# A change to a kernel

A Trainium2 kernel in raw Bass. Each change is traced through the code before it is run; then its result is given, and at the end why.

## The inputs

From the reference program:

~~~python
D_MODEL = 1024
BATCH = 1
SEQ = 1024
DEPTH = 1
CONV_CH = D_MODEL
CONV_WIDTH = 31
HEAD_DIM = 128
HEADS_PER_GROUP = 4
ATTN_GROUPS = ((128, 1), (512, 4), (2048, 16))
N_GROUPS = len(ATTN_GROUPS)
N_ATTN_HEADS = HEADS_PER_GROUP * N_GROUPS
ATTN_WIDTH = N_ATTN_HEADS * HEAD_DIM
ATTN_OUT_WIDTH = HEADS_PER_GROUP * HEAD_DIM
BLOCK = 128
D_FF = 2816
EPS = 1e-6
IN_WIDTH = 2 * CONV_CH + 3 * ATTN_WIDTH + 2 * D_MODEL
kernel_name = "hybrid_conformer_dilated_attn_block"
_drawn_inputs = setup_inputs
def setup_inputs(seed: int = 0) -> dict:
    key = jax.random.key(seed)
    ks = jax.random.split(key, 24)
    def w(k, shape, fan_in):
        return jax.random.normal(k, shape, jnp.float32) * (fan_in ** -0.5)
    def gain(k, shape):
        return 1.0 + 0.02 * jax.random.normal(k, shape, jnp.float32)
    def small(k, shape):
        return 0.02 * jax.random.normal(k, shape, jnp.float32)
    Lr = DEPTH
    return {
        "x": jax.random.normal(ks[0], (BATCH, SEQ, D_MODEL), jnp.float32),
        "ffn1_norm": gain(ks[1], (Lr, D_MODEL)),
        "ffn1_w_gate": w(ks[2], (Lr, D_MODEL, D_FF), D_MODEL),
        "ffn1_w_up": w(ks[3], (Lr, D_MODEL, D_FF), D_MODEL),
        "ffn1_w_down": w(ks[4], (Lr, D_FF, D_MODEL), D_FF),
        "mix_norm": gain(ks[5], (Lr, D_MODEL)),
        "w_in": w(ks[6], (Lr, D_MODEL, IN_WIDTH), D_MODEL),
        "conv_dw_kernel": w(ks[7], (Lr, CONV_WIDTH, CONV_CH), CONV_WIDTH),
        "conv_dw_bias": small(ks[8], (Lr, CONV_CH)),
        "conv_ln_gain": gain(ks[9], (Lr, CONV_CH)),
        "conv_ln_bias": small(ks[10], (Lr, CONV_CH)),
        "conv_w_out": w(ks[11], (Lr, CONV_CH, D_MODEL), CONV_CH),
        "attn_w_out": w(ks[12], (Lr, ATTN_OUT_WIDTH, D_MODEL), ATTN_OUT_WIDTH),
        "w_o": w(ks[13], (Lr, D_MODEL, D_MODEL), D_MODEL),
        "ffn2_norm": gain(ks[14], (Lr, D_MODEL)),
        "ffn2_w_gate": w(ks[15], (Lr, D_MODEL, D_FF), D_MODEL),
        "ffn2_w_up": w(ks[16], (Lr, D_MODEL, D_FF), D_MODEL),
        "ffn2_w_down": w(ks[17], (Lr, D_FF, D_MODEL), D_FF),
        "final_norm": gain(ks[18], (D_MODEL,)),
    }
def setup_inputs(seed=0):
    import zlib
    import numpy as np
    out = dict(_drawn_inputs(seed))
    spreads = {}
    factors = {'ffn1_norm': 6.014,
     'mix_norm': 6.257,
     'conv_dw_bias': 34.26,
     'conv_ln_gain': 172.755,
     'conv_ln_bias': 177.68,
     'ffn2_norm': 28.902,
     'final_norm': 24.284}
    for name, (base, spread) in spreads.items():
        noise = np.random.default_rng([zlib.crc32(name.encode()), seed]).standard_normal(out[name].shape)
        drawn = base * np.exp(spread * noise) if base else spread * noise
        out[name] = __import__('jax').numpy.asarray(drawn.astype(out[name].dtype))
    for name, factor in factors.items():
        out[name] = (out[name] * factor).astype(out[name].dtype)
    return out
~~~

## The kernel

This version passes the check below. Parts that the changes do not touch are left out, as marked.

~~~python
from contextlib import ExitStack
import numpy as np
import concourse.bass as bass
from concourse import mybir
F32 = mybir.dt.float32
F32R = mybir.dt.float32r
ALU = mybir.AluOpType
ACT = mybir.ActivationFunctionType
AXX = mybir.AxisListType.X
P = 128
SEQ = 1024
D_MODEL = 1024
KT = D_MODEL // P
HALF = 512
D_FF = 2816
CHUNKS = D_FF // (2 * P)
TAPS = 31
PAD = TAPS - 1
ZROW = PAD + SEQ
SLOTS = 4
GROUPS = 3
DILATION = (1, 4, 16)
SCALE = float(P) ** -0.5
EPS = 1e-6
MASKED = 1e30
NBLK = SEQ // P
PAIRS = NBLK // 2
FFN_SLABS = 6 * CHUNKS
A_SLABS = 2 * KT
B_UNITS = 22
SLAB_A = FFN_SLABS
SLAB_B = SLAB_A + A_SLABS
SLAB_C = SLAB_B + 2 * B_UNITS
SLAB_D = SLAB_C + KT
SLAB_E = SLAB_D + 4
SLAB_F = SLAB_E + KT
SLAB_G = SLAB_F + KT
N_SLABS = SLAB_G + FFN_SLABS
V_NORM1, V_MIX, V_NORM2, V_FINAL, V_LNG, V_LNB, V_DWB = range(0, 56, 8)
V_TAPS = 56
N_VEC = V_TAPS + KT * TAPS
C_IDENT, C_MEAN = 0, P
N_CONST = 2 * P
N_SLOPES = SLOTS * GROUPS
N_DIST = 512 + 256
def build_block(nc, w_slabs, x_in, vecs, consts, slopes_in, dists, out):
    x_kept = nc.dram_tensor("x_kept", (KT, P, SEQ), F32, kind="Internal").ap()
    o_kept = nc.dram_tensor("o_kept", (SLOTS, GROUPS, P, SEQ), F32, kind="Internal").ap()
    factors_kept = nc.dram_tensor("factors_kept", (SLOTS, GROUPS, SEQ), F32, kind="Internal").ap()
    gates_kept = nc.dram_tensor("gates_kept", (2 * KT, P, SEQ), F32, kind="Internal").ap()
    with ExitStack() as ctx:
        def alloc(name, shape, dt=F32, scope=ctx):
            return scope.enter_context(nc.sbuf_tensor(name, shape, dt))
        def sem(name):
            return ctx.enter_context(nc.semaphore(name))
        raw = alloc("raw", [P, 2, 1024])
        w_hi = [alloc(f"w_hi{i}", [P, 1024], F32R) for i in range(2)]
        w_lo = [alloc(f"w_lo{i}", [P, 1024], F32R) for i in range(2)]
# ... lines 59 to 61 left out
        acc = alloc("acc", [P, SEQ])
        gbuf = alloc("gbuf", [P, 2, HALF])
        hid = alloc("hid", [P, 2, HALF])
        vec = alloc("vec", [P, N_VEC])
        const = alloc("const", [P, N_CONST])
# ... lines 67 to 70 left out
        with ExitStack() as mixer:
            zbuf = alloc("zbuf", [P, KT + 1, ZROW], scope=mixer)
            slopes = alloc("slopes", [P, N_SLOPES], scope=mixer)
            m_stat = alloc("m_stat", [P, SLOTS, GROUPS, NBLK], scope=mixer)
            d_stat = alloc("d_stat", [P, SLOTS, GROUPS, NBLK], scope=mixer)
            with ExitStack() as attention:
                dist = alloc("dist", [P, N_DIST], scope=attention)
# ... lines 78 to 85 left out
            with ExitStack() as ahead:
                o_ahead = []
                for name in ("a_hi", "a_lo"):
                    alloc(f"slots_0_1_of_{name}", [P, 2, SEQ], scope=ahead)
                    o_ahead.append(alloc(f"o_under_{name}", [P, 4, HALF], scope=ahead))
            with ExitStack() as merging:
                a_hi = alloc("a_hi", [P, SLOTS, SEQ], F32R, scope=merging)
                a_lo = alloc("a_lo", [P, SLOTS, SEQ], F32R, scope=merging)
                m_rows = alloc("m_rows", [P, GROUPS, SEQ], scope=merging)
                d_rows = alloc("d_rows", [P, GROUPS, SEQ], scope=merging)
                y_mean = alloc("y_mean", [P, SEQ], scope=merging)
        x_t = alloc("x_t", [P, KT, SEQ])
        with ExitStack() as ffn:
            f_hi = alloc("f_hi", [P, 2, SEQ], F32R, scope=ffn)
            f_lo = alloc("f_lo", [P, 2, SEQ], F32R, scope=ffn)
        with ExitStack() as mixed:
            alloc("gap", [P, KT * (ZROW - SEQ) + 16], scope=mixed)
            mx_hi = alloc("mx_hi", [P, KT, SEQ], F32R, scope=mixed)
            mx_lo = alloc("mx_lo", [P, KT, SEQ], F32R, scope=mixed)
        dist_full = dist[:, 0:512]
        dist_diag = dist[:, 512:768].rearrange("p (a k) -> p a k", a=2)
        o_after = d_rows[:, :, :].rearrange("p g (r t) -> p r g t", r=2)
        factor_back = m_rows[:, :, :].rearrange("p g (r t) -> p r g t", r=2)
        y_square = zbuf[:, KT, 0:SEQ].rearrange("p (h t) -> p h t", h=2)
        ps = ctx.enter_context(nc.psum_tensor("ps", [P, 8, HALF], F32))
        def bank(b):
            return ps[:, b, :]
        slab_loaded = [sem(f"slab_loaded{i}") for i in range(2)]
        slab_rounded, slab_split, slab_used = sem("slab_rounded"), sem("slab_split"), sem("slab_used")
        one_made = sem("one_made")
        vec_loaded, const_loaded, slopes_loaded, dist_loaded = (
            sem("vec_loaded"), sem("const_loaded"), sem("slopes_loaded"), sem("dist_loaded"))
        x_loaded = [[sem(f"x_loaded{d}_{h}") for h in range(2)] for d in range(KT)]
        x_back = [sem(f"x_back{d}") for d in range(KT)]
        x_stored = sem("x_stored")
        gate_ready, gate_scaled, gate_act, gate_weighted = (
            sem("gate_ready"), sem("gate_scaled"), sem("gate_act"), sem("gate_weighted"))
        up_ready, gated, f_rounded, f_ready = (
            sem("up_ready"), sem("gated"), sem("f_rounded"), sem("f_ready"))
        down_ready, down_added = sem("down_ready"), sem("down_added")
        prep_scaled, prep_rounded, prep_ready = sem("prep_scaled"), sem("prep_rounded"), sem("prep_ready")
        squared, square_added = sem("squared"), sem("square_added")
        mean_ready, mean_shifted, root_ready, rstd_ready = (
            sem("mean_ready"), sem("mean_shifted"), sem("root_ready"), sem("rstd_ready"))
        conv_step, ysum_added = sem("conv_step"), sem("ysum_added")
        proj_ready, proj_used = sem("proj_ready"), sem("proj_used")
        side_act = sem("side_act")
        side_stored = [sem(f"side_stored{h}") for h in range(2)]
        scores_ready, s_made, max_made, max_negated = (
            sem("scores_ready"), sem("s_made"), sem("max_made"), sem("max_negated"))
        p_ready, pt_turned, pt_ready = sem("p_ready"), sem("pt_turned"), sem("pt_ready")
        o_ready, o_saved, o_stored = sem("o_ready"), sem("o_saved"), sem("o_stored")
        v_turned, v_ready = sem("v_turned"), sem("v_ready")
        rows_turned, rows_ready, row_step, weights_ready = (
            sem("rows_turned"), sem("rows_ready"), sem("row_step"), sem("weights_ready"))
        exp_ready = sem("exp_ready")
        mean_saved = sem("mean_saved")
        ymean_ready, centred, ysquared, ysquare_added = (
            sem("ymean_ready"), sem("centred"), sem("ysquared"), sem("ysquare_added"))
        factors_stored, factor_used, merge_step = sem("factors_stored"), sem("factor_used"), sem("merge_step")
        factor_loaded = [sem(f"factor_loaded{i}") for i in range(2)]
# ... lines 147 to 151 left out
        ya_ready, ya_used = sem("ya_ready"), sem("ya_used")
        yc_ready, yc_gated, mixed_made, mx_rounded, mx_ready = (
            sem("yc_ready"), sem("yc_gated"), sem("mixed_made"), sem("mx_rounded"), sem("mx_ready"))
        wo_ready, wo_added = sem("wo_ready"), sem("wo_added")
        final_made, out_stored = sem("final_made"), sem("out_stored")
        rstd_spread = sem("rstd_spread")
        def tokens(h):
            return slice(h * HALF, (h + 1) * HALF)
        def down_tile(i):
            return 4 * (i // 8) + i % 4, i // 4 % 2
        def tile_major(i):
            return i // 2, i % 2
        def o_back(n):
            return o_ahead[n][:, 0:GROUPS] if n < 2 else o_after[:, n % 2]
        def half_major(i):
            return i % KT, i // KT
        def split_natural(ap, dil, h):
            return ap.rearrange("p (i r) -> p r i", r=dil) if dil > 1 else ap
        def split_permuted(ap, dil, h):
            if dil == 1:
                return ap[:, tokens(h)]
            n = HALF // dil
            return ap.rearrange("p (r i) -> p r i", r=dil)[:, :, h * n:(h + 1) * n]
        def pair_in_natural(ap, dil, j):
            if dil == 1:
                return ap[:, 2 * P * j:2 * P * (j + 1)]
            n = 2 * P * dil // SEQ
            v = ap.rearrange("p (i r) -> p r i", r=dil)
            return v[:, n * j:n * (j + 1), :]
        def pair_psum(ap, dil):
            n = 2 * P * dil // SEQ
            return ap.rearrange("p (r i) -> p r i", r=n) if dil > 1 else ap
        def has_prev(g, b):
            return (b > 0, b % 2 == 1, False)[g]
        def pair_span(g, j, x):
            if g == 2:
                return x.rearrange("p (a k) -> p a k", a=2)[:, :, P:2 * P]
            return x if has_prev(g, 2 * j) else x[:, P:512]
        block = ctx.enter_context(nc.Block())
        @block.sync
# ... lines 192 to 207 left out
        def _(pool):
            nc.gpsimd.memset(one[:, :], 1.0).then_inc(one_made, 1)
            pool.wait_ge(one_made, 1)
            def split(it, i):
                pool.wait_ge(slab_loaded[i], it * 16 + 16)
                nc.gpsimd.tensor_tensor(w_hi[i][:, :], raw[:, i], one[:, :].to_broadcast([P, 1024]), ALU.mult).then_inc(slab_rounded, 1)
                pool.wait_ge(slab_rounded, it * 2 + (i + 1))
                nc.gpsimd.tensor_tensor(w_lo[i][:, :], raw[:, i], w_hi[i][:, :].bitcast(F32),
                                        ALU.subtract).then_inc(slab_split, 1)
            for i in range(2):
                split(0, i)
            def split_next(it, i):
                pool.wait_ge(slab_used, it * 2 + i)
                split(it, i)
            def centre(i):
                d, h = tile_major(i)
                pool.wait_ge(mean_saved, h + 1)
                nc.gpsimd.tensor_tensor(zbuf[:, d, tokens(h)], zbuf[:, d, tokens(h)], y_mean[:, tokens(h)],
                                        ALU.subtract).then_inc(centred, 1)
            def add_ysquare(i):
                d, h = tile_major(i)
                pool.wait_ge(ysquared, i + 1)
                if d == 0:
                    nc.gpsimd.tensor_copy(acc[:, tokens(h)], y_square[:, h]).then_inc(ysquare_added, 1)
                else:
                    pool.wait_ge(ysquare_added, i - 1)
                    nc.gpsimd.tensor_tensor(acc[:, tokens(h)], acc[:, tokens(h)], y_square[:, h],
                                            ALU.add).then_inc(ysquare_added, 1)
            with pool.Fori(1, SLAB_C // 2) as it:
                for i in range(2):
                    split_next(it, i)
            sums_before = (0, 0, 2, 4, 6, 8, 11, 14, 17)
            for n in range(8):
                split_next(SLAB_C // 2 + n // 2, n % 2)
                for i in range(sums_before[n], sums_before[n + 1]):
                    if i < 16:
                        centre(i)
                    if 1 <= i <= 16:
                        add_ysquare(i - 1)
            with pool.Fori(SLAB_C // 2 + 4, N_SLABS // 2) as it:
                for i in range(2):
                    split_next(it, i)
        @block.tensor
        def _(pe):
            def products(dst, slot, cols, moving, done, opens_slab=False, before=None):
                last = len(cols) - 1
                for k, (c, (m_hi, m_lo)) in enumerate(zip(cols, moving)):
                    if before is not None:
                        before(k)
                    first = pe.matmul(dst, w_hi[slot][:, c], m_hi, start=(k == 0), stop=False)
                    if opens_slab and k == 0:
                        first.then_inc(slab_used, 1)
                    pe.matmul(dst, w_hi[slot][:, c], m_lo, start=False, stop=False)
                    end = pe.matmul(dst, w_lo[slot][:, c], m_hi, start=False, stop=(k == last))
                end.then_inc(done, 1)
            def model_products(dst, slot, h, done, a=h_hi, b=h_lo, before=None):
                products(dst, slot, [slice(k * P, (k + 1) * P) for k in range(KT)],
                         [(a[:, k, tokens(h)], b[:, k, tokens(h)]) for k in range(KT)],
                         done, opens_slab=(h == 0), before=before)
            def tiles_made(made, n, where, h):
                count = {where(i): n + i + 1 for i in range(16)}
                return lambda k: pe.wait_ge(made, count[k, h])
            def statistics(n, src_ready, banks=(6, 7), done=mean_ready):
                pe.wait_ge(const_loaded, 16)
                pe.wait_ge(src_ready, n)
                for h in range(2):
                    pe.matmul(bank(banks[h]), mean_ones, acc[:, tokens(h)],
                              start=True, stop=True).then_inc(done, 1)
            def gated_chunk(c, slab, free, after_two=None, making=None):
                for f in range(2):
                    for w, done in enumerate((gate_ready, up_ready)):
                        for h in range(2):
                            if h == 0:
                                pe.wait_ge(slab_split, slab + (2 * f + w + 1))
                            free(4 * f + 2 * w + h)
                            model_products(bank(4 * f + 2 * w + h), w, h, done,
                                           before=making(h) if making and f + w == 0 else None)
                    if f == 0 and after_two is not None:
                        after_two()
# ... lines 287 to 302 left out
            def first_free(sem_before, count, b, n):
                if b >= 6:
                    pe.wait_ge(mean_shifted, 2 * n + b - 5)
                elif sem_before is not None:
                    pe.wait_ge(sem_before, count + b)
# ... lines 308 to 311 left out
            def first_statistics(sem_before, count, n):
                pe.wait_ge(sem_before, count)
                statistics(n, square_added)
# ... lines 315 to 321 left out
            def proj_half(b, u, h):
                hu = 2 * u + h
                if h == 0:
                    pe.wait_ge(slab_split, b * B_UNITS + (SLAB_B + u + 1))
                if hu > 3:
                    pe.wait_ge(proj_used, b * 44 + (hu - 3))
                else:
                    pe.wait_ge(gate_scaled if hu < 2 else gated, 4 * (CHUNKS + 3) + hu % 2 + 1)
                if hu == 3:
                    pe.wait_ge(proj_used, b * 43 + 1)
                model_products(bank(hu % 4), u % 2, h, proj_ready)
            def attend(b, m, p):
# ... lines 334 to 358 left out
                if p < PAIRS:
                    pe.wait_ge(proj_used, b * 44 + (6 * m + 4))
                    if 4 * m + p:
                        pe.wait_ge(s_made, a4 + p)
# ... lines 363 to 370 left out
                if p < 2:
                    pe.wait_ge(proj_used, b * 44 + (6 * m + 6))
                    if 2 * m + p:
                        pe.wait_ge(v_ready, a2 + p)
# ... lines 375 to 378 left out
            with pe.Fori(0, 2) as b:
                for hu in range(2 * B_UNITS):
# ... lines 381 to 384 left out
                    if 6 <= hu < 42:
                        attend(b, hu // 6 - 1, hu % 6)
                pe.wait_ge(proj_used, b * 44 + 43)
            def stat_rows(i):
                src = (m_stat, d_stat)[i // 3]
                if i == 1:
                    pe.wait_ge(mean_saved, 2)
                if i > 1:
                    pe.wait_ge(rows_ready, i - 1)
                for blk in range(NBLK):
                    last = pe.transpose(ps[0:SLOTS, 4 + i % 2 * 2 + blk // 4, (blk % 4) * P:(blk % 4 + 1) * P],
                                        src[:, :, i % 3, blk], ident)
                last.then_inc(rows_turned, 1)
            for hu in range(2 * KT):
                if hu % 2 == 0:
                    pe.wait_ge(slab_split, SLAB_C + hu // 2 + 1)
                if hu < 4:
                    pe.wait_ge(proj_used, 88 + hu - 3)
                elif hu < 6:
                    pe.wait_ge(rows_ready, 5)
                else:
                    pe.wait_ge(proj_used, 88 + hu - 5)
                model_products(bank(hu % 6), hu // 2 % 2, hu % 2, proj_ready)
                if hu == 0:
                    pe.wait_ge(o_saved, 48)
                    statistics(KT + 1, ysum_added, (6, 7), ymean_ready)
                    stat_rows(0)
                if hu == 1:
                    stat_rows(1)
                    stat_rows(2)
                if hu == 2:
                    stat_rows(3)
                    stat_rows(4)
                    stat_rows(5)
                if hu == 15:
                    pe.wait_ge(rows_ready, 6)
                    statistics(16, ysquare_added)
            pe.wait_ge(slab_split, SLAB_D + 1)
            for k in range(SLOTS):
                for i in range(4):
                    d, h = tile_major(i)
                    c = slice(k * 256 + d * P, k * 256 + (d + 1) * P)
                    if k == 0:
                        pe.wait_ge(proj_used, 101 + i)
                    if d == 0:
                        pe.wait_ge(a_ready, 2 * k + h + 1)
                    first = pe.matmul(bank(i), w_hi[0][:, c], a_hi[:, k, tokens(h)], start=(k == 0), stop=False)
                    if k == 0 and i == 0:
                        first.then_inc(slab_used, 1)
                    pe.matmul(bank(i), w_hi[0][:, c], a_lo[:, k, tokens(h)], start=False, stop=False)
                    end = pe.matmul(bank(i), w_lo[0][:, c], a_hi[:, k, tokens(h)], start=False,
                                    stop=(k == SLOTS - 1))
                    if k == SLOTS - 1:
                        end.then_inc(ya_ready, 1)
            for i in range(4, 16):
                d, h = tile_major(i)
                if i % 4 == 0:
                    pe.wait_ge(slab_split, SLAB_D + i // 4 + 1)
                if i < 6:
                    pe.wait_ge(proj_used, 95 + i)
                elif i < 8:
                    pe.wait_ge(mean_shifted, 6)
                else:
                    pe.wait_ge(ya_used, i - 7)
                products(bank(i % 8), i // 4 % 2,
                         [slice(k * 256 + (d % 2) * P, k * 256 + (d % 2 + 1) * P) for k in range(SLOTS)],
                         [(a_hi[:, k, tokens(h)], a_lo[:, k, tokens(h)]) for k in range(SLOTS)],
                         ya_ready, opens_slab=(i % 4 == 0))
            for i in range(16):
                if i % 2 == 0:
                    pe.wait_ge(slab_split, SLAB_E + i // 2 + 1)
                if i < 8:
                    pe.wait_ge(ya_used, i + 9)
                else:
                    pe.wait_ge(yc_gated, i - 7)
                model_products(bank(i % 8), i // 2 % 2, i % 2, yc_ready,
                               before=tiles_made(norm_ready, 0, tile_major, i) if i < 2 else None)
            for i in range(16):
                if i % 2 == 0:
                    pe.wait_ge(slab_split, SLAB_F + i // 2 + 1)
                if i < 8:
                    pe.wait_ge(yc_gated, i + 9)
                else:
                    pe.wait_ge(wo_added, i - 7)
                model_products(bank(i % 8), i // 2 % 2, i % 2, wo_ready, mx_hi, mx_lo,
                               before=tiles_made(mx_ready, 0, tile_major, i) if i < 2 else None)
            ffn_chunk(CHUNKS + 4, CHUNKS, SLAB_G, lambda b: first_free(wo_added, 9, b, 3),
                      lambda: first_statistics(wo_added, 16, 48),
                      lambda h: tiles_made(prep_ready, 32, tile_major, h))
            with pe.Fori(CHUNKS + 1, 2 * CHUNKS) as c:
                ffn_chunk(c + 4, c, c * 6 + (SLAB_G - 6 * CHUNKS),
                          lambda b: pe.wait_ge(down_added, c * 16 + (b - 7)))
            pe.wait_ge(down_added, 32 * CHUNKS)
            pe.wait_ge(square_added, 64)
            for blk in range(NBLK):
                last = pe.matmul(ps[:, 6, blk:blk + 1], acc[:, blk * P:(blk + 1) * P], mean_ones[:, 0:1],
                                 start=True, stop=True)
            last.then_inc(mean_ready, 1)
            pe.wait_ge(rstd_ready, 9)
            for blk in range(NBLK):
                last = pe.matmul(ps[:, blk // 4, (blk % 4) * P:(blk % 4 + 1) * P],
                                 tok_rstd[:, blk:blk + 1].to_broadcast([P, P]), ident, start=True, stop=True)
                if blk % 4 == 3:
                    last.then_inc(rstd_spread, 1)
        @block.scalar
        def _(act):
            act.dma_start(vec[:, :], vecs).then_inc(vec_loaded, 16)
            for d in range(KT):
                act.dma_start(x_t[:, d, tokens(0)], x_in[d][:, tokens(0)]).then_inc(x_loaded[d][0], 16)
            def prep(n, where, squares=False):
                for i in range(16):
                    d, h = where(i)
                    act.wait_ge(prep_scaled, 16 * n + i + 1)
                    nc.scalar.activation(h_hi[:, d, tokens(h)], hid[:, i % 2], ACT.Copy).then_inc(prep_rounded, 1)
                    if n == 1 and h == 1:
                        act.dma_start(x_kept[d], x_t[:, d]).then_inc(x_stored, 16)
                    if squares:
                        square(n, i, where)
            def square(n, i, where):
                d, h = where(i)
                if i >= 2:
                    act.wait_ge(square_added, 16 * n + i - 1)
                nc.scalar.activation(gbuf[:, i % 2], x_t[:, d, tokens(h)], ACT.Square).then_inc(squared, 1)
            def squares(n, where):
                for i in range(16):
                    square(n, i, where)
            def root(n, dst=rstd):
                for h in range(2):
                    act.wait_ge(mean_shifted, 2 * n + h + 1)
                    nc.scalar.activation(dst[:, tokens(h)], dst[:, tokens(h)], ACT.Sqrt).then_inc(root_ready, 1)
            def gate(c, f, func):
                for h in range(2):
                    act.wait_ge(gate_scaled, c * 4 + (2 * f + h + 1))
                    nc.scalar.activation(gbuf[:, h], gbuf[:, h], func).then_inc(gate_act, 1)
            def ffn_chunk(c):
                for f in range(2):
                    gate(c, f, ACT.Silu)
                    for h in range(2):
                        act.wait_ge(gated, c * 4 + (2 * f + h + 1))
                        nc.scalar.activation(f_hi[:, f, tokens(h)], hid[:, h], ACT.Copy).then_inc(f_rounded, 1)
            prep(0, half_major)
            squares(0, half_major)
# ... lines 527 to 539 left out
            def side_gate(n, tile, h):
                nc.scalar.activation(gbuf[:, h], gbuf[:, h], ACT.Sigmoid).then_inc(side_act, 1)
                act.wait_ge(side_act, n)
                act.dma_start(gates_kept[tile][:, tokens(h)], gbuf[:, h]).then_inc(side_stored[h], 16)
            def attend(b, m, p):
                g = m % GROUPS
# ... lines 546 to 574 left out
            with act.Fori(0, 2) as b:
                for hu in range(6, 2 * B_UNITS):
                    if hu >= 36:
                        i = hu - 36
                        act.wait_ge(proj_used, b * 44 + (hu + 1))
                        side_gate(b * 8 + (i + 1), b * 4 + i // 2, i % 2)
                    if hu < 42:
                        attend(b, hu // 6 - 1, hu % 6)
                act.wait_ge(o_stored, b * 96 + 96)
            def side(i):
                act.wait_ge(proj_used, 89 + i)
                side_gate(17 + i, KT + i // 2, i % 2)
            def rows(i):
                dst, dil = (m_rows, d_rows)[i // 3][0:SLOTS, i % 3, :], DILATION[i % 3]
                act.wait_ge(rows_turned, i + 1)
                for h in range(2):
                    src = ps[0:SLOTS, 4 + i % 2 * 2 + h, :]
                    if dil == 1:
                        view = dst[:, tokens(h)]
                    else:
                        view = dst.rearrange("p (i r) -> p r i", r=dil)[:, h * dil // 2:(h + 1) * dil // 2, :]
                        src = src.rearrange("p (r i) -> p r i", r=dil // 2)
                    last = nc.scalar.activation(view, src, ACT.Copy)
                last.then_inc(rows_ready, 1)
            def ysquare(i):
                d, h = tile_major(i)
                act.wait_ge(centred, i + 1)
                if i >= 2:
                    act.wait_ge(ysquare_added, i - 1)
                nc.scalar.activation(y_square[:, h], zbuf[:, d, tokens(h)], ACT.Square).then_inc(ysquared, 1)
            def ysquares(first, end):
                for i in range(first, end):
                    ysquare(i)
            def merge(n):
                s, h = tile_major(n)
                act.wait_ge(merged, n + 1)
                nc.scalar.activation(a_hi[:, s, tokens(h)], o_back(n)[:, 0], ACT.Copy).then_inc(a_rounded, 1)
            def load_o(n):
                s, h = tile_major(n)
                act.dma_start(o_back(n), o_kept[s].rearrange("g e t -> e g t")[:, :, tokens(h)])\
                   .then_inc(o_back_loaded[n % 4], 16)
            def load_factors(n):
                s, h = tile_major(n)
                act.dma_start(factor_back[:, n % 2],
                              factors_kept[s:s + 1, :, tokens(h)].to_broadcast([P, GROUPS, HALF]))\
                   .then_inc(factor_loaded[n % 2], 16)
            side(0)
            for h in range(2):
                act.wait_ge(ymean_ready, h + 1)
                nc.scalar.activation(y_mean[:, tokens(h)], bank(6 + h), ACT.Copy).then_inc(mean_saved, 1)
            rows(0)
            side(1)
# ... lines 627 to 639 left out
            ysquares(3, 4)
            act.wait_ge(o_stored, 16 * SLOTS * GROUPS)
            load_o(0)
            load_o(1)
            side(4)
            ysquares(4, 6)
            act.wait_ge(weights_ready, 3)
            act.dma_start(factors_kept, m_rows[0:SLOTS, :, :]).then_inc(factors_stored, 16)
            side(5)
            act.wait_ge(factors_stored, 16)
# ... lines 650 to 670 left out
            def load_gate(n):
                if n >= 2:
                    act.wait_ge(ya_used if n < 18 else yc_gated, n - 1 if n < 18 else n - 17)
                tile, h = tile_major(n)
                act.dma_start(gbuf[:, n % 2], gates_kept[(tile + KT) % (2 * KT)][:, tokens(h)])\
                   .then_inc(gate_back[n % 2], 16)
# ... lines 677 to 680 left out
            for i in range(16):
# ... lines 682 to 685 left out
                act.wait_ge(norm_act, i + 1)
                nc.scalar.activation(h_hi[:, d, tokens(h)], hid[:, i % 2], ACT.Copy).then_inc(norm_rounded, 1)
                if i >= 1:
                    load_gate(i + 1)
            load_gate(17)
            for i in range(16):
                d, h = tile_major(i)
                act.wait_ge(mixed_made, i + 1)
                nc.scalar.activation(mx_hi[:, d, tokens(h)], hid[:, i % 2], ACT.Copy).then_inc(mx_rounded, 1)
                if i + 2 < 16:
                    load_gate(18 + i)
# ... lines 697 to 710 left out
        def _(dve):
            v = nc.vector
            def prep_scale(n, i, gain, where):
                d, h = where(i)
                if i >= 2:
                    dve.wait_ge(prep_ready, 16 * n + i - 1)
                v.tensor_scalar(hid[:, i % 2], x_t[:, d, tokens(h)], vec[:, gain + d:gain + d + 1], None,
                                ALU.mult).then_inc(prep_scaled, 1)
            def prep_rest(n, i, where):
                d, h = where(i)
                dve.wait_ge(prep_rounded, 16 * n + i + 1)
                v.tensor_tensor(h_lo[:, d, tokens(h)], hid[:, i % 2], h_hi[:, d, tokens(h)].bitcast(F32),
                                ALU.subtract).then_inc(prep_ready, 1)
            def add_square(n, i, where):
                d, h = where(i)
                dve.wait_ge(squared, 16 * n + i + 1)
                if d == 0:
                    v.tensor_copy(acc[:, tokens(h)], gbuf[:, i % 2]).then_inc(square_added, 1)
                else:
                    before = max(k for k in range(i) if where(k)[1] == h)
                    dve.wait_ge(square_added, 16 * n + before + 1)
                    v.tensor_tensor(acc[:, tokens(h)], acc[:, tokens(h)], gbuf[:, i % 2],
                                    ALU.add).then_inc(square_added, 1)
            def inverse_root(n, m, dst=rstd):
                for h in range(2):
                    dve.wait_ge(mean_ready, 2 * n + h + 1)
                    v.tensor_scalar(dst[:, tokens(h)], bank(6 + h), EPS, None, ALU.add).then_inc(mean_shifted, 1)
                for h in range(2):
                    dve.wait_ge(root_ready, m + h + 1)
                    v.reciprocal(dst[:, tokens(h)], dst[:, tokens(h)]).then_inc(rstd_ready, 1)
                dve.wait_ge(rstd_ready, 2 * n + 2)
            def gate(c, f, first=False):
                for h in range(2):
                    dve.wait_ge(gate_ready, c * 4 + (2 * f + h + 1))
                    if f == 1 or not first:
                        dve.wait_ge(gated, c * 4 + (2 * f + h - 1))
                    v.tensor_tensor(gbuf[:, h], bank(4 * f + h), rstd[:, tokens(h)], ALU.mult)\
                     .then_inc(gate_scaled, 1)
                    dve.wait_ge(gate_act, c * 4 + (2 * f + h + 1))
                    v.tensor_tensor(gbuf[:, h], gbuf[:, h], rstd[:, tokens(h)], ALU.mult)\
                     .then_inc(gate_weighted, 1)
            def up(c, f, h, dst):
                dve.wait_ge(up_ready, c * 4 + (2 * f + h + 1))
                dve.wait_ge(gate_weighted, c * 4 + (2 * f + h + 1))
                v.tensor_tensor(dst, bank(4 * f + 2 + h), gbuf[:, h], ALU.mult).then_inc(gated, 1)
            def ffn_gates(c, cf, first=False):
                for f in range(2):
                    gate(c, f, first)
                    for h in range(2):
                        if f == 1:
                            dve.wait_ge(f_ready, cf * 4 + (h + 1))
                        up(c, f, h, hid[:, h])
                        dve.wait_ge(f_rounded, cf * 4 + (2 * f + h + 1))
                        v.tensor_tensor(f_lo[:, f, tokens(h)], hid[:, h], f_hi[:, f, tokens(h)].bitcast(F32),
                                        ALU.subtract).then_inc(f_ready, 1)
            def add_down(cd, i):
                d, h = down_tile(i)
                dve.wait_ge(down_ready, cd * 16 + (i + 1))
                v.scalar_tensor_tensor(x_t[:, d, tokens(h)], bank(i % 8), 0.5, x_t[:, d, tokens(h)],
                                       ALU.mult, ALU.add).then_inc(down_added, 1)
            dve.wait_ge(vec_loaded, 16)
            for i in range(17):
# ... lines 773 to 799 left out
            dve.wait_ge(x_stored, 16 * KT)
            v.memset(zbuf[:, :, 0:PAD], 0.0).then_inc(conv_step, 1)
            v.memset(acc[:, :], 0.0).then_inc(ysum_added, 1)
            def conv_taps(tile, first, end):
                y = zbuf[:, tile, 0:SEQ]
                for t in range(first, end):
# ... lines 806 to 811 left out
                    else:
                        dve.wait_ge(conv_step, tile * TAPS + (t + 1))
                        v.scalar_tensor_tensor(y, z, k, y, ALU.mult, ALU.add).then_inc(conv_step, 1)
                if end == TAPS:
                    dve.wait_ge(conv_step, tile * TAPS + (TAPS + 1))
# ... lines 817 to 830 left out
            def take_proj(b, u, h):
                m, kind = u // 3, u % 3
                dil = DILATION[m % GROUPS]
                dst = (q_t[:, m % 2, :], k_t[:, m % 2, :], v_t[:, :])[kind]
                dve.wait_ge(proj_ready, b * 44 + (2 * u + h + 1))
                v.tensor_tensor(split_permuted(dst, dil, h), split_natural(bank((2 * u + h) % 4), dil, h),
                                split_natural(rstd[:, tokens(h)], dil, h), ALU.mult).then_inc(proj_used, 1)
            def take_gate(b, u, h, n, src):
                dve.wait_ge(proj_ready, b * 44 + (2 * u + h + 1))
                if n is not None:
                    dve.wait_ge(side_stored[h], n)
                v.tensor_tensor(gbuf[:, h], src, rstd[:, tokens(h)], ALU.mult).then_inc(proj_used, 1)
            def soften(b, m, p):
                g = m % GROUPS
# ... lines 845 to 848 left out
                v.scalar_tensor_tensor(pair_span(g, p, dst), d, slopes[:, bass.ds(slot * GROUPS + g, 1)],
                                       pair_span(g, p, ps[:, 4, :]), ALU.mult, ALU.add).then_inc(s_made, 1)
                dve.wait_ge(s_made, a4 + (p + 1))
                peaks = m_stat[:, slot, g, 2 * p:2 * p + 2]
# ... lines 853 to 858 left out
                dve.wait_ge(max_made, a4 * 2 + (2 * p + 2))
                v.tensor_scalar(neg_max[:, p % 2, :], peaks, -SCALE, None, ALU.mult).then_inc(max_negated, 1)
            dve.wait_ge(slopes_loaded, 16)
            dve.wait_ge(dist_loaded, 16)
# ... lines 863 to 878 left out
            def side(i):
                take_gate(2, i // 2, i % 2, 128 + 16 * (i // 2), bank(i % 6))
# ... lines 881 to 884 left out
            d_g = [d_rows[0:SLOTS, g, :] for g in range(GROUPS)]
            dve.wait_ge(rows_ready, 3)
            v.tensor_tensor(top, m_g[0], m_g[1], ALU.max).then_inc(row_step, 1)
            dve.wait_ge(row_step, 1)
# ... lines 889 to 892 left out
            side(2)
            dve.wait_ge(rows_ready, 6)
            for g in range(GROUPS):
                dve.wait_ge(exp_ready, g + 1)
                v.tensor_tensor(d_g[g], d_g[g], m_g[g], ALU.mult).then_inc(row_step, 1)
            side(3)
            side(4)
# ... lines 900 to 906 left out
            for g in range(GROUPS):
                v.tensor_tensor(m_g[g], m_g[g], d_g[0], ALU.mult).then_inc(weights_ready, 1)
            for i in range(5, 8):
                side(i)
            def merge(n):
# ... lines 912 to 915 left out
                for g in range(GROUPS):
                    v.tensor_tensor(o[g], o[g], factor_back[:, n % 2, g], ALU.mult).then_inc(factor_used, 1)
                dve.wait_ge(factor_used, GROUPS * n + 2)
                v.tensor_tensor(o[0], o[0], o[1], ALU.add).then_inc(merge_step, 1)
# ... lines 920 to 922 left out
                dve.wait_ge(a_rounded, n + 1)
                v.tensor_tensor(a_lo[:, s, tokens(h)], o[0], a_hi[:, s, tokens(h)].bitcast(F32),
                                ALU.subtract).then_inc(a_ready, 1)
            for n in range(8):
                merge(n)
                side(8 + n)
                if n == 6:
                    for h in range(2):
                        dve.wait_ge(mean_ready, 4 + h + 1)
                        v.tensor_scalar(acc[:, tokens(h)], bank(6 + h), EPS, None, ALU.add).then_inc(mean_shifted, 1)
            for h in range(2):
                dve.wait_ge(root_ready, 4 + h + 1)
                v.reciprocal(acc[:, tokens(h)], acc[:, tokens(h)]).then_inc(rstd_ready, 1)
            dve.wait_ge(rstd_ready, 6)
            for i in range(17):
                if i < 16:
                    d, h = tile_major(i)
                    if i >= 2:
                        dve.wait_ge(norm_ready, i - 1)
                    v.scalar_tensor_tensor(hid[:, i % 2], zbuf[:, d, tokens(h)], vec[:, V_LNG + d:V_LNG + d + 1],
                                           acc[:, tokens(h)], ALU.mult, ALU.mult).then_inc(norm_made, 1)
                if i >= 1:
                    d, h = tile_major(i - 1)
                    dve.wait_ge(norm_rounded, i)
                    v.tensor_tensor(h_lo[:, d, tokens(h)], hid[:, (i - 1) % 2], h_hi[:, d, tokens(h)].bitcast(F32),
                                    ALU.subtract).then_inc(norm_ready, 1)
                    dve.wait_ge(ya_ready, i)
                    dve.wait_ge(gate_back[(i - 1) % 2], 16 * ((i - 1) // 2 + 1))
                    v.tensor_tensor(zbuf[:, d, tokens(h)], bank((i - 1) % 8), gbuf[:, (i - 1) % 2],
                                    ALU.mult).then_inc(ya_used, 1)
            for i in range(17):
                if i < 16:
                    d, h = tile_major(i)
                    dve.wait_ge(yc_ready, i + 1)
                    dve.wait_ge(gate_back[i % 2], 16 * (8 + i // 2 + 1))
                    dve.wait_ge(mx_ready if i >= 2 else norm_ready, i - 1 if i >= 2 else 16)
                    v.tensor_tensor(hid[:, i % 2], bank(i % 8), gbuf[:, i % 2], ALU.mult).then_inc(yc_gated, 1)
                    dve.wait_ge(yc_gated, i + 1)
                    dve.wait_ge(ya_used, i + 1)
                    v.tensor_tensor(hid[:, i % 2], hid[:, i % 2], zbuf[:, d, tokens(h)], ALU.add)\
                     .then_inc(mixed_made, 1)
                if i >= 1:
                    d, h = tile_major(i - 1)
                    dve.wait_ge(mx_rounded, i)
                    v.tensor_tensor(mx_lo[:, d, tokens(h)], hid[:, (i - 1) % 2], mx_hi[:, d, tokens(h)].bitcast(F32),
                                    ALU.subtract).then_inc(mx_ready, 1)
            for i in range(17):
                if i < 16:
                    d, h = tile_major(i)
                    dve.wait_ge(wo_ready, i + 1)
                    dve.wait_ge(x_back[d], 16)
                    v.tensor_tensor(x_t[:, d, tokens(h)], bank(i % 8), x_t[:, d, tokens(h)], ALU.add)\
                     .then_inc(wo_added, 1)
                    dve.wait_ge(wo_added, i + 1)
                    prep_scale(2, i, V_NORM2, tile_major)
                if i >= 1:
                    prep_rest(2, i - 1, tile_major)
                    add_square(2, i - 1, tile_major)
            inverse_root(3, 6)
            ffn_gates(CHUNKS + 4, CHUNKS)
            for i in range(16):
                add_down(CHUNKS, i)
            with dve.Fori(CHUNKS + 1, 2 * CHUNKS - 1) as c:
                ffn_gates(c + 4, c)
# ... lines 987 to 998 left out
            for i in range(16):
                d, h = half_major(i)
                dve.wait_ge(rstd_spread, h + 1)
                v.scalar_tensor_tensor(x_t[:, d, tokens(h)], x_t[:, d, tokens(h)], vec[:, V_FINAL + d:V_FINAL + d + 1],
                                       bank(h), ALU.mult, ALU.mult).then_inc(final_made, 1)
def _shape_constants():
    consts = np.zeros((P, N_CONST), np.float32)
    consts[:, C_IDENT:C_IDENT + P] = np.eye(P)
    consts[:, C_MEAN:C_MEAN + P] = 1.0 / D_MODEL
    slope_cols = np.zeros((P, N_SLOPES), np.float32)
    heads = np.arange(1, SLOTS * GROUPS + 1, dtype=np.float32)
    slopes = np.power(np.float32(2.0), -8.0 * heads / np.float32(SLOTS * GROUPS))
    for s in range(SLOTS):
        for g in range(GROUPS):
            slope_cols[:, s * GROUPS + g] = -slopes[g * SLOTS + s] * DILATION[g] / SCALE
# ... lines 1014 to 1020 left out
    return consts, slope_cols, dists
def _columns(w, first):
    return w[:, first:first + P].reshape(KT, P, P).transpose(1, 0, 2).reshape(P, 1024)
def _ffn_slabs(gate, up, down):
    for c in range(CHUNKS):
        for f in range(2):
            yield _columns(gate, (2 * c + f) * P)
            yield _columns(up, (2 * c + f) * P)
        rows = down[2 * c * P:2 * (c + 1) * P].reshape(2, P, 2, HALF)
        for j in range(2):
            yield rows[:, :, j].transpose(1, 0, 2).reshape(P, 1024)
# ... lines 1032 to 1057 left out
def kernel(**inputs):
# ... lines 1059 to 1075 left out
    args = [nc.dram_tensor(n, a.shape, F32, kind="ExternalInput").ap() for n, a in arrays.items()]
    out = nc.dram_tensor("out_t", (KT, P, SEQ), F32, kind="ExternalOutput").ap()
# ... lines 1078 to 1081 left out
~~~

## The check

Each version is built for the chip and then run in the instruction-level simulator with its race detector on. The run must end, and the outputs must be finite and agree with the reference within bounds. A version can fail by a data race, a semaphore race, a deadlock, NaN or inf, wrong values, a read of memory that it has not written, or a refusal by the build. The simulator fills memory that was never written with NaN and refuses most reads of bytes that still belong to an earlier tile.

## Change 1, to the kernel above

~~~diff
--- before.py
+++ after.py
@@ -110,6 +110,9 @@
         ps = ctx.enter_context(nc.psum_tensor("ps", [P, 8, HALF], F32))
         def bank(b):
             return ps[:, b, :]
+        projection_banks = (4, 5, 0, 1, 2, 3, 6, 7)
+        def projection_bank(i):
+            return bank(projection_banks[i % 8])
         slab_loaded = [sem(f"slab_loaded{i}") for i in range(2)]
         slab_rounded, slab_split, slab_used = sem("slab_rounded"), sem("slab_split"), sem("slab_used")
         one_made = sem("one_made")
@@ -236,7 +239,7 @@
             with pool.Fori(1, SLAB_C // 2) as it:
                 for i in range(2):
                     split_next(it, i)
-            sums_before = (0, 0, 2, 4, 6, 8, 11, 14, 17)
+            sums_before = (0, 0, 2, 5, 7, 8, 10, 12, 17)
             for n in range(8):
                 split_next(SLAB_C // 2 + n // 2, n % 2)
                 for i in range(sums_before[n], sums_before[n + 1]):
@@ -416,37 +419,37 @@
                     stat_rows(3)
                     stat_rows(4)
                     stat_rows(5)
-                if hu == 15:
-                    pe.wait_ge(rows_ready, 6)
-                    statistics(16, ysquare_added)
             pe.wait_ge(slab_split, SLAB_D + 1)
             for k in range(SLOTS):
                 for i in range(4):
                     d, h = tile_major(i)
                     c = slice(k * 256 + d * P, k * 256 + (d + 1) * P)
                     if k == 0:
-                        pe.wait_ge(proj_used, 101 + i)
+                        pe.wait_ge(proj_used, 99 + i)
                     if d == 0:
                         pe.wait_ge(a_ready, 2 * k + h + 1)
-                    first = pe.matmul(bank(i), w_hi[0][:, c], a_hi[:, k, tokens(h)], start=(k == 0), stop=False)
+                    first = pe.matmul(projection_bank(i), w_hi[0][:, c], a_hi[:, k, tokens(h)], start=(k == 0), stop=False)
                     if k == 0 and i == 0:
                         first.then_inc(slab_used, 1)
-                    pe.matmul(bank(i), w_hi[0][:, c], a_lo[:, k, tokens(h)], start=False, stop=False)
-                    end = pe.matmul(bank(i), w_lo[0][:, c], a_hi[:, k, tokens(h)], start=False,
-                                    stop=(k == SLOTS - 1))
+                    pe.matmul(projection_bank(i), w_hi[0][:, c], a_lo[:, k, tokens(h)], start=False, stop=False)
+                    end = pe.matmul(projection_bank(i), w_lo[0][:, c], a_hi[:, k, tokens(h)],
+                                    start=False, stop=(k == SLOTS - 1))
                     if k == SLOTS - 1:
                         end.then_inc(ya_ready, 1)
+                if k == 1:
+                    pe.wait_ge(rows_ready, 6)
+                    statistics(16, ysquare_added)
             for i in range(4, 16):
                 d, h = tile_major(i)
                 if i % 4 == 0:
                     pe.wait_ge(slab_split, SLAB_D + i // 4 + 1)
                 if i < 6:
-                    pe.wait_ge(proj_used, 95 + i)
+                    pe.wait_ge(proj_used, 99 + i)
                 elif i < 8:
                     pe.wait_ge(mean_shifted, 6)
                 else:
                     pe.wait_ge(ya_used, i - 7)
-                products(bank(i % 8), i // 4 % 2,
+                products(projection_bank(i), i // 4 % 2,
                          [slice(k * 256 + (d % 2) * P, k * 256 + (d % 2 + 1) * P) for k in range(SLOTS)],
                          [(a_hi[:, k, tokens(h)], a_lo[:, k, tokens(h)]) for k in range(SLOTS)],
                          ya_ready, opens_slab=(i % 4 == 0))
@@ -457,13 +460,13 @@
                     pe.wait_ge(ya_used, i + 9)
                 else:
                     pe.wait_ge(yc_gated, i - 7)
-                model_products(bank(i % 8), i // 2 % 2, i % 2, yc_ready,
+                model_products(projection_bank(i), i // 2 % 2, i % 2, yc_ready,
                                before=tiles_made(norm_ready, 0, tile_major, i) if i < 2 else None)
             for i in range(16):
                 if i % 2 == 0:
                     pe.wait_ge(slab_split, SLAB_F + i // 2 + 1)
                 if i < 8:
-                    pe.wait_ge(yc_gated, i + 9)
+                    pe.wait_ge(yc_gated, 9 + projection_banks.index(i))
                 else:
                     pe.wait_ge(wo_added, i - 7)
                 model_products(bank(i % 8), i // 2 % 2, i % 2, wo_ready, mx_hi, mx_lo,
@@ -948,7 +951,7 @@
                                     ALU.subtract).then_inc(norm_ready, 1)
                     dve.wait_ge(ya_ready, i)
                     dve.wait_ge(gate_back[(i - 1) % 2], 16 * ((i - 1) // 2 + 1))
-                    v.tensor_tensor(zbuf[:, d, tokens(h)], bank((i - 1) % 8), gbuf[:, (i - 1) % 2],
+                    v.tensor_tensor(zbuf[:, d, tokens(h)], projection_bank(i - 1), gbuf[:, (i - 1) % 2],
                                     ALU.mult).then_inc(ya_used, 1)
             for i in range(17):
                 if i < 16:
@@ -956,7 +959,7 @@
                     dve.wait_ge(yc_ready, i + 1)
                     dve.wait_ge(gate_back[i % 2], 16 * (8 + i // 2 + 1))
                     dve.wait_ge(mx_ready if i >= 2 else norm_ready, i - 1 if i >= 2 else 16)
-                    v.tensor_tensor(hid[:, i % 2], bank(i % 8), gbuf[:, i % 2], ALU.mult).then_inc(yc_gated, 1)
+                    v.tensor_tensor(hid[:, i % 2], projection_bank(i), gbuf[:, i % 2], ALU.mult).then_inc(yc_gated, 1)
                     dve.wait_ge(yc_gated, i + 1)
                     dve.wait_ge(ya_used, i + 1)
                     v.tensor_tensor(hid[:, i % 2], hid[:, i % 2], zbuf[:, d, tokens(h)], ALU.add)\
~~~

### Trace

**Step 1. The hunks.**
- H1: a tuple `projection_banks = (4, 5, 0, 1, 2, 3, 6, 7)` and `projection_bank(i)`, views of `ps`.
- H2: the Pool table `sums_before`, which places `centre` and `add_ysquare` (zbuf, acc, y_square; centred, ysquare_added) among the splits of slabs C..C+7.
- H3: `statistics(16, ysquare_added)` (banks 6, 7; mean_ready) moves from hu 15 to after k == 1 of the first four ya tiles; these tiles move to banks 4, 5, 0, 1 with waits 99 + i.
- H4: ya tiles 4..15 use projection banks; tiles 4, 5 wait 99 + i.
- H5: yc tiles use projection banks.
- H6: wo tiles 0..7 wait on yc_gated `9 + projection_banks.index(i)`.
- H7, H8: Vector reads of ya and yc use the mapped banks.

**Step 2. H1, names and operands.** The tuple is defined in `build_block` after `bank`, before all the engine bodies. Every index is `i % 8`, and `.index(i)` is called only for i in 0..7, all present. Each view is one 2 KiB bank, so one matmul output still fits it.

**Step 3. H3 and H4, bank release.** Does each ya tile wait for the last reader of its new bank? The projections before it write `bank(hu % 6)`, and `side(hu)` raises proj_used to 89 + hu (88 from the loop).
- i=0, bank 4: last hu 10, freed at 99. The wait is 99.
- i=1, bank 5: hu 11, 100. The wait is 100.
- i=2, bank 0: hu 12, 101; i=3, bank 1: hu 13, 102. Waits 101 and 102.
- i=4, bank 2: hu 14, 103; i=5, bank 3: hu 15, 104. Waits 103 and 104.
- i=6, 7, banks 6, 7: the statistics, read by Vector before `mean_shifted` reaches 6.

All the `proj_used` waits are exact. Banks 4 and 5 also held `stat_rows` 0, 2, 4; hu 4 waited `rows_ready` 5 before overwriting bank 4, so those readers are older still.

**Step 4. Statistics inside open groups.** Banks 4, 5, 0, 1 hold partial sums when the two `start=True` matmuls run. Would they clear the partial sums' bits? The Trainium skill's PSUM page says that `first_mm` clears only the bank containing its output, over the quadrants written. Those are banks 6 and 7, where no group is open. The groups resume with `start=False` at k=2 on untouched bits. Banks 6, 7 last held odd `stat_rows`, read by Scalar's `rows`; `pe.wait_ge(rows_ready, 6)` closes that.

**Step 5. Can Vector and Tensor lock?** Vector runs merge(n), side(8+n), and at n=6 stops for `mean_ready` 5 and 6. By then it has done side(14), so proj_used is 103, and merge(6), so a_ready is 7. Tensor before the statistics needs:
- k=0: proj_used 99..102, a_ready 1 and 2;
- k=1: a_ready 3 and 4.

All precede the stop. side(14) needs hu 14, which Tensor issued before the ya tiles; hu 14 waits proj_used 97, side(8); hu 15 waits 98, side(9). After the statistics, k=2 needs a_ready 5, 6 (done), and k=3 needs 7, 8, where merge(7) follows the stop. With k == 2 in place of k == 1 the need would be merge(5), still earlier; there is slack.

**Step 6. New dependence on slab D.** The statistics now also lie behind `slab_split, SLAB_D + 1`. Slabs: A=66, B=82, C=126, D=134. Pool's split of D follows its n=7 sums and waits slab_used 134, raised by hu 14's first matmul (slab C+7). The sums end with `add_ysquare(15)`, which the statistics require anyhow through `ysquare_added` 16. No wait there names mean_ready or mean_shifted. The sync loads of `raw` are left out; the loads of slabs are otherwise untouched.

**Step 7. H2, the Pool table by hand.** New trips: n=1 i 0,1; n=2 i 2,3,4; n=3 i 5,6; n=4 i 7; n=5 i 8,9; n=6 i 10,11; n=7 i 12..16. All 0..16 occur once. Old ends of n=2..6 were 4, 6, 8, 11, 14; new are 5, 7, 8, 10, 12.

Items moved earlier: at n=2, `centre(4)` and `add_ysquare(3)`. The latter needs ysquare(3), in `ysquares(3, 4)`, which Scalar issues before `side(4)`; so it lies behind no later projection than hu 3, and slabs C..C+2 are split. ysquare(3) waits centred 4 and ysquare_added 2, both given at i=3 and i=2. At n=3, `add_ysquare(5)` needs ysquare(5), in `ysquares(4, 6)` after side(4). side(4) needs hu 4 on slab C+2, split; centred 6 comes from i=5 just before. Scalar's `weights_ready` wait comes after. What lies in the left-out Scalar lines before `ysquares(3, 4)` cannot include side(4), which is printed after.

**Step 8. Items moved later.** Could `centre(10)`, `centre(12)` or `centre(13)` be wanted by Scalar before Pool can reach it? Pool's n=6 split waits slab_used 132, hu 10 opened. hu 10 waits proj_used 93, Vector's side(4), which needs Scalar only through earlier stores. So centre(10) is reached once ysquare(8) has run.
The n=7 split waits 133, hu 12 opened: proj_used 95, side(6). `side(6)` waits for the store of side(4), which Scalar issues in printed lines holding ysquares below 6. Pool's n=6 sums need ysquare(10) only, older than ysquare(12). Provided Scalar's squares keep ascending order, as its counting semaphores require, every wait points backwards. The left-out Scalar lines 650 to 670 cannot reverse that.

**Step 9. acc and y_square.** The first copy into acc stays at i=1, n=1, after mean_saved, hence after the y-mean matmuls read acc. Vector overwrites `acc[:, tokens(h)]` only after mean_ready 4 + h + 1, raised by the matmul that read that half. The parity slots of `y_square` keep their `i - 1` waits.

**Step 10. H4 tail and H5.** ya i=8 writes bank 4 after ya_used 1, tile 0, the same bank; i=15 writes bank 7 after ya_used 8, tile 7. yc i=0 writes bank 4 after ya_used 9, tile 8; i=7 after 16. yc i≥8 waits yc_gated i-7, tile i-8. H7 uses `projection_bank(i - 1)` for tile i-1, and H8 `projection_bank(i)`, so reader and writer agree.

**Step 11. H6.** wo tile i writes plain bank i, last held by yc tile 8 + index(i). Waits: i=0 → 11 (tile 10), 1 → 12, 2 → 13, 3 → 14, 4 → 9, 5 → 10, 6 → 15, 7 → 16. Each equals tile + 1. Vector's yc loop waits only on yc, gates and mx_ready, none produced by wo, so reaching 16 does not lock. wo i≥8 and the Vector wo reads keep `bank(i % 8)`, consistent.

**Step 12. h_hi overwrite.** Norm writes h_hi after side(15), hence after hu 15's matmuls; moving the statistics does not alter this. mx_hi may lie over a_hi, but its first write follows yc_ready, which Tensor raises after all ya matmuls.

**Step 13. Weighing.** No fault was found. The riskiest access is ya tile 0 writing bank 4 while later projections are still being read; `pe.wait_ge(proj_used, 99 + i)` closes it exactly. The next risk, the statistics' late place against Vector's stop at n=6, is closed by a_ready 4 and proj_used 102 preceding it. The remaining doubt lies in unprinted Scalar and sync lines. The forecast is a pass.

Verdict before the run: it passes the check (chance of passing: 92 in 100).

### Result

The version passed the check.

## Why change 1 passed

A near version deadlocked:

~~~text
DeadlockException: Deadlock detected!
simulate(): machine quiescent with 39 timeline(s) still parked — deadlock:
  core 0 I-10654: parked on SemWait { wait: SyncWait { sync_type: semaphore, id: 150, ant_name: Some("mean_ready"), wait_mode: sem_ge_imm, wait_value: Some(5), wait_reg: None }, receive_overhead_ns: 7 }
  core 0 I-11498: parked on SemWait { wait: SyncWait { sync_type: semaphore, id: 103, ant_name: Some("slab_split"), wait_mode: sem_ge_reg, wait_value: None, wait_reg: Some("SP_tmp_70") }, receive_overhead_ns: 0 }
[cut]
~~~

From that version to this one (the hunks that bear on the fault; 5 others are left out):

~~~diff
--- before.py
+++ after.py
@@ -111,4 +111,7 @@
         def bank(b):
             return ps[:, b, :]
+        projection_banks = (4, 5, 0, 1, 2, 3, 6, 7)
+        def projection_bank(i):
+            return bank(projection_banks[i % 8])
         slab_loaded = [sem(f"slab_loaded{i}") for i in range(2)]
         slab_rounded, slab_split, slab_used = sem("slab_rounded"), sem("slab_split"), sem("slab_used")
@@ -423,13 +426,13 @@
                     c = slice(k * 256 + d * P, k * 256 + (d + 1) * P)
                     if k == 0:
-                        pe.wait_ge(proj_used, 101 + i)
+                        pe.wait_ge(proj_used, 99 + i)
                     if d == 0:
                         pe.wait_ge(a_ready, 2 * k + h + 1)
-                    first = pe.matmul(bank(i), w_hi[0][:, c], a_hi[:, k, tokens(h)], start=(k == 0), stop=False)
+                    first = pe.matmul(projection_bank(i), w_hi[0][:, c], a_hi[:, k, tokens(h)], start=(k == 0), stop=False)
                     if k == 0 and i == 0:
                         first.then_inc(slab_used, 1)
-                    pe.matmul(bank(i), w_hi[0][:, c], a_lo[:, k, tokens(h)], start=False, stop=False)
-                    end = pe.matmul(bank(i), w_lo[0][:, c], a_hi[:, k, tokens(h)], start=False,
-                                    stop=(k == SLOTS - 1))
+                    pe.matmul(projection_bank(i), w_hi[0][:, c], a_lo[:, k, tokens(h)], start=False, stop=False)
+                    end = pe.matmul(projection_bank(i), w_lo[0][:, c], a_hi[:, k, tokens(h)],
+                                    start=False, stop=(k == SLOTS - 1))
                     if k == SLOTS - 1:
                         end.then_inc(ya_ready, 1)
~~~

The place that could most easily break is `statistics(16, ysquare_added)`, which now follows the k == 1 pass. Vector stops at `n == 6` for `mean_ready` 5, having finished only `side(14)`, that is `proj_used` 103. Every `proj_used` wait Tensor makes before the statistics must therefore be met by 103.

`pe.wait_ge(proj_used, 99 + i)` asks at most 102. The four tiles use banks 4, 5, 0, 1, last held by hu 10 to 13 and freed at 99 to 102, so the lower counts are also exact releases. The `a_ready` waits reach only 4, and `merge(6)` has raised it to 7.

The near version kept banks 0 to 3 and `pe.wait_ge(proj_used, 101 + i)`. At i = 3 it needs 104, which `side(15)` raises only after Vector's stop: a cycle. The message shows an instruction parked on `mean_ready` with value 5, likely that Vector wait. Tensor's partner wait is not in the printed part, and the parked `slab_split` wait is likely a consequence.

In the kernel before change 1 the same `101 + i` was safe because the statistics ran at hu 15, ahead of those waits. The deciding rule is in the code: no wait ahead of the matmul that raises `mean_ready` may need a later Vector step.

The trace in hindsight. The forecast was right, and step 5 decided it: it set Vector's stop at `proj_used` 103 and `a_ready` 7 against Tensor's needs of 102 and 4. Step 3 supplied the other half, the bank releases at 99 to 102. No step's conclusion proved false, but two lists of waits are too short: step 8 says that Vector's `side(4)` needs Scalar only through stores, though Vector reaches it behind `rows_ready` 6, which Scalar raises, and step 11 leaves out the yc loop's waits on `norm_ready`, `ya_used` and `mx_rounded`, none of which wo produces. Step 5 tested moving the statistics to k == 2 but not the old wait of 104, which was the near version's failure. Steps 7 and 8 rested partly on left-out Scalar lines, step 8 on the assumption that the squares keep ascending order; the pass settles that doubt for the simulator. A chip run is not run.

To carry over. When a producing matmul is moved behind other waits on its queue, compare the largest count awaited ahead of it with the count the consuming engine has reached where it stops for that product. If reassigned banks lower those counts, recheck each against the bank's last reader.
